# A change to a kernel

A Trainium2 kernel in Tile. Each change is traced through the code before it is run; then its result is given, and at the end why.

## The inputs

From the reference program:

~~~python
D_MODEL = 1024
BATCH = 1
SEQ = 512
DEPTH = 1
DEC_BATCH = 8
DEC_SEQ = 1
PAST_LEN = 4096
PAGE_SIZE = 128
GM_WIDTH = D_MODEL
GM_GROUPS = 4
GM_GROUP_DIM = GM_WIDTH // GM_GROUPS
GM_CHUNK = 128
RET_HEADS = 4
RET_DK = D_MODEL // RET_HEADS
RET_DV = 2 * RET_DK
RET_QK = RET_HEADS * RET_DK
RET_V = RET_HEADS * RET_DV
RET_CHUNK = 128
ROPE_BASE = 10000.0
D_FF = 4 * D_MODEL
EPS = 1e-6
IN_WIDTH = 2 * GM_WIDTH + 2 * RET_QK + 2 * RET_V + 2 * D_MODEL
SPLITS = [GM_WIDTH, 2 * GM_WIDTH, 2 * GM_WIDTH + RET_QK, 2 * GM_WIDTH + 2 * RET_QK,
          2 * GM_WIDTH + 2 * RET_QK + RET_V, 2 * GM_WIDTH + 2 * RET_QK + 2 * RET_V]
kernel_name = "hybrid_gmlp_retention_decoder_step"
_first_inputs = setup_inputs
_narrow_inputs = setup_inputs
~~~

The reference program's inputs, by name, type and shape:

~~~text
x_prompt: float32 [1, 512, 1024]
x_sample: float32 [8, 1, 1024]
state_ret: float32 [1, 8, 4, 256, 512]
norm_mix_g: float32 [1, 1024]
w_in: float32 [1, 1024, 10240]
b_gate: float32 [1, 2048]
gm_ln_g: float32 [1, 1024]
gm_ln_b: float32 [1, 1024]
gm_w_s: float32 [1, 4, 128, 128]
gm_b_s: float32 [1, 4, 128]
w_proj_gm: float32 [1, 1024, 1024]
w_proj_ret: float32 [1, 2048, 1024]
w_out: float32 [1, 1024, 1024]
norm_ffn_g: float32 [1, 1024]
w_up: float32 [1, 1024, 4096]
w_down: float32 [1, 4096, 1024]
norm_final_g: float32 [1024]
~~~

## The kernel

This version passes the check below. Parts that the changes do not touch are left out, as marked.

~~~python
from contextlib import ExitStack
import numpy as np
import concourse.bass as bass
import concourse.tile as tile
from concourse import mybir
from concourse._compat import with_exitstack
F32 = mybir.dt.float32
R = mybir.dt.float32r
AF = mybir.ActivationFunctionType
ALU = mybir.AluOpType
PSUM = bass.MemoryType.PSUM
DRAM = bass.MemoryType.DRAM
P = 128
DM = 1024
SEQ = 512
NS = 8
HC = 260
NH = 4
DK = 256
DV = 512
FF = 4096
EPS = 1e-6
PAST = 4096
N_WARM = 22
LA = 4
PRODS = ("1", "2", "4", "6", "5", "7", "3")
STEPS = ((4, 1, 1, 1), (2, 2, 2, 1), (2, 2, 3, 0))
PLAIN = (("a", 0, 0), ("b", 0, 128), ("c", 4, 0), ("d", 4, 128))
WHERE = {**{q: (k, c) for q, k, c in PLAIN}, "1": (0, 0), "2": (4, 0), "4": (4, 128), "7": ("s", 0), "5": ("s", 1), "6": ("s", 2), "3": ("s", 3)}
OPERAND = {"1": 0, "2": 2, "3": 3, "5": 4, "7": 5, "6": 6, "4": 7}
BANK = {"1": "A", "6": "A", "7": "A", "5": "B", "3": "B", "2": "C", "4": "D"}
NC = 8
GAPS = ((7, 7, 1, 12, 9), (7, 4, 5, 3, 4), (7, 3, 3, 5, 11), (8, 5, 14, 4, 7))
U0, V0, Q0, K0, VR0, GR0, GA0, GB0 = 0, 1024, 2048, 3072, 4096, 6144, 8192, 9216
def f32(ap):
    return ap.bitcast(F32)
def ffn_order():
    for q in "abcd":
# ... lines 39 to 51 left out
def ccols(c):
    return c // 2, (c % 2) * 128
@with_exitstack
def trunk_kernel(ctx: ExitStack, tc: tile.TileContext, t: dict, o: dict):
    nc = tc.nc
    V, S, PE, G = nc.vector, nc.scalar, nc.tensor, nc.gpsimd
    gam = [1.0 - 2.0 ** (-5.0 - h) for h in range(NH)]
    base = ctx.enter_context(tc.tile_pool(name="base", bufs=1))
    ps_mm = ctx.enter_context(tc.tile_pool(name="ps_mm", bufs=2, space=PSUM))
    psx = ExitStack()
    ps_s = psx.enter_context(tc.tile_pool(name="ps_s", bufs=1, space=PSUM))
    ps_x = psx.enter_context(tc.tile_pool(name="ps_x", bufs=2, space=PSUM))
    dram = ctx.enter_context(tc.tile_pool(name="dram", bufs=1, space=DRAM))
    h1_d = dram.tile([8, P, 2 * HC], F32, name="h1_d")
    gb_d = dram.tile([8, P, 2 * HC], F32, name="gb_d")
    row_d = [dram.tile([NS, 1024], F32, name=f"row_d{h}") for h in range(NH)]
    w_in = t["w_in"][0]
    tasks, done = [], set()
    def advance(T):
        try:
            w = next(T[0])
            T[1] = 1 if w is None else w
            return True
        except StopIteration:
            return False
    def spawn(g, now=True):
        T = [g, 1]
        if not now or advance(T):
            tasks.append(T)
    def micro():
        for T in list(tasks):
            if isinstance(T[1], int):
                T[1] -= 1
                if T[1] > 0:
                    continue
            elif not T[1]():
                continue
            if not advance(T):
                tasks.remove(T)
    def has(*keys):
        return lambda: all(k in done for k in keys)
    def until(*keys):
        n = 0
        while not has(*keys)():
            micro()
            n += 1
            assert n < 2000, [k for k in keys if k not in done]
    blocks, halves, sums_of = [], [], set()
    def add_block(src, uses):
        blocks.append(src)
        halves.extend((len(blocks) - 1, k0, c0, label) for label, k0, c0 in uses)
    def add_run(w, c, n, label, i0=0):
        for i in range(0, n, 2):
            add_block(w[:, c + 128 * i:c + 128 * (i + 2)],
                      [(f"{label}{i0 + i + j}", 4 * kh, 128 * j) for j in range(2) for kh in range(2)])
    def add_seven(src, label):
        sums_of.add(len(blocks))
        halves.extend((len(blocks), *WHERE[q], f"{label}_{q}") for q in PRODS)
        blocks.append(src)
    def add_pb(h):
        for i in range(2):
            add_block(t["w_proj_ret"][0][DV * h:DV * (h + 1), 512 * i:512 * (i + 1)],
                      [(f"pb{h}_{4 * i + j}", 0, 128 * j) for j in range(4)])
    def build_stream():
# ... lines 116 to 124 left out
        for h in range(NH):
            add_run(w_in, K0 + DK * h, 2, f"k{h}_")
            add_run(w_in, Q0 + DK * h, 2, f"q{h}_")
            add_run(w_in, VR0 + DV * h, 4, f"vr{h}_")
            add_run(w_in, GR0 + DV * h, 2, f"gr{h}_")
            if h:
                add_pb(h - 1)
            add_run(w_in, GR0 + DV * h + 256, 2, f"gr{h}_", 2)
        add_run(w_in, GB0, 8, "gb")
        add_pb(NH - 1)
# ... lines 135 to 152 left out
    for b, k0, _, _ in halves:
        reads[b] += k0 != "s"
    nth, count = [], [0] * len(blocks)
    for b, _, _, _ in halves:
        nth.append(count[b])
        count[b] += 1
    st = {"part": 0, "split": 0, "use": 0, "sums": 0, "wpool": lambda i: (base, LA + 1)}
    def load_to(n, need=0):
        while st["part"] < min(n, 4 * len(blocks)):
            i, part = divmod(st["part"], 4)
            src = blocks[i]
            kt = src.shape[0] // P
            if part == 0:
                if i >= 3 and reads[i - 3]:
                    assert i > need, i
                    return
                raw_t[i] = base.tile([P, kt, src.shape[1]], F32, tag="raw", bufs=3, name="raw")
            ks = slice(kt * part // 4, kt * (part + 1) // 4)
            nc.sync.dma_start(out=raw_t[i][:, ks], in_=src.rearrange("(k p) c -> p k c", p=P)[:, ks])
            st["part"] += 1
    def sums(b):
        while st["sums"]:
            yield
        st["sums"] = 4
        raw = raw_t[b]
        q11, q12, q21, q22 = (raw[:, k:k + 4, c:c + 128] for c in (0, 128) for k in (0, 4))
        z = sum_t[b] = st["stile"]()
        yield
        for i, x, y in ((1, q21, q22), (2, z[:, 1], q11), (0, q21, q11), (3, z[:, 2], q12)):
# ... lines 182 to 185 left out
    def split(i):
        b, k0, c0, _ = halves[i]
        load_to(4 * (b + 1), b)
        if b in sums_of and b not in sum_t:
            sum_t[b] = None
            spawn(sums(b), now=False)
        pool, bufs = st["wpool"](i)
        wh = pool.tile([P, 4, 128], R, tag="wh", bufs=bufs, name="wh")
        wl = pool.tile([P, 4, 128], R, tag="wl", bufs=bufs, name="wl")
# ... lines 195 to 202 left out
        reads[b] -= k0 != "s"
        st["sums"] -= k0 == "s"
        wt[i] = (wh, wl)
    def split_to(n):
        while st["split"] <= min(n, len(halves) - 1):
            spawn(split(st["split"]))
            st["split"] += 1
    def take(label):
        i = st["use"]
        assert halves[i][3] == label, (halves[i], label)
        split_to(i + LA)
        b, j = halves[i][0], nth[i]
        load_to(4 * (b + 2) + (-(-4 * j // (count[b] - 1)) if j else 0))
        while i not in wt:
            micro()
        st["use"] += 1
        return wt.pop(i)
    def prod(ps, w2, j, k, x2, hhs, first, last):
        (wh, wl), (xh_, xl_) = w2, x2
        for q, (w, x) in enumerate(((wh, xh_), (wh, xl_), (wl, xh_))):
            for hh in hhs:
                PE.matmul(ps[:, hh, :HC], lhsT=w[:, j, :], rhs=x[:, k, hh, :],
                          start=(first and q == 0), stop=(last and q == 2))
    def half(ps, label, x2, k0, first, last, need=None):
        w2 = take(label)
        for j in range(4):
            micro()
            if need is not None:
                until((need, k0 + j))
            prod(ps, w2, j, k0 + j, x2, (0, 1), first and j == 0, last and j == 3)
    def mm_tile():
        return ps_mm.tile([P, 2, 512], F32, tag="mm", name="mm")
    def x_tile():
        return ps_x.tile([P, 4, 128], F32, tag="x", name="xps")
    def item(label, x2, need=None, ps=None):
        ps = mm_tile() if ps is None else ps
        half(ps, label, x2, 0, True, False, need)
        half(ps, label, x2, 4, False, True, need)
        return ps
    def tmp():
        return base.tile([P, 2, HC], F32, tag="tmp", bufs=4, name="tmp")
    def tmp4():
        r = base.tile([P, 2 * HC], F32, tag="m4", bufs=2, name="tmp4")
        return r[:, :512].rearrange("p (a b) -> p a b", a=4)
    def hilo(oh, ol, src):
        S.activation(out=oh, in_=src, func=AF.Copy)
        yield
        V.tensor_tensor(out=ol, in0=src, in1=f32(oh), op=ALU.subtract)
    def flat(z):
        return z.rearrange("p h c -> p (h c)")
    def hs8(z):
        return z.rearrange("p (h s) -> p h s", h=2)
    def halves_of(pt):
        return pt.rearrange("p (h a) b -> p h (a b)", h=2)
    gm = ExitStack()
    xp = ExitStack()
    xpool = xp.enter_context(tc.tile_pool(name="xpool", bufs=1, side="right"))
    gpool = gm.enter_context(tc.tile_pool(name="gpool", bufs=1))
    ident = base.tile([P, P], F32, name="ident")
    xT = gpool.tile([P, 8, 2, HC], F32, tag="gu", name="xT")
    vec = base.tile([P, 40], F32, name="vec")
    src0 = blocks[0].rearrange("(k p) c -> p k c", p=P)
    raw0 = raw_t[0] = base.tile([P, 8, 256], F32, tag="raw", bufs=3, name="raw")
    st["part"] = 4
    def x_in(a, b):
        nc.sync.dma_start(out=xT[:, a:b], in_=t["xT"][:, a:b])
    def w_in0(a, b):
        nc.sync.dma_start(out=raw0[:, a:b], in_=src0[:, a:b])
# ... lines 271 to 282 left out
    ones = base.tile([P, P], F32, name="ones")
    V.memset(ones, 1.0)
    warm = ones.bitcast(mybir.dt.bfloat16)
    neghalf = base.tile([P, 8], F32, name="neghalf")
    G.memset(neghalf, -0.5)
    S.activation(out=neghalf, in_=neghalf, func=AF.Copy)
    ps_w = ps_s.tile([P, 2, 512], F32, tag="st", name="ps_w")
    for i in range(N_WARM):
        PE.matmul(ps_w[:, i % 2, :256], lhsT=warm[:, :P], rhs=warm, start=True, stop=True)
    xh = xpool.tile([P, 8, 2, HC], R, name="xh")
    xl = xpool.tile([P, 8, 2, HC], R, name="xl")
    X = (xh, xl)
    fw = [(base.tile([P, 4, 128], R, tag="wh", bufs=LA + 1, name="wh"),
           base.tile([P, 4, 128], R, tag="wl", bufs=LA + 1, name="wl")) for _ in range(4)]
    st["split"] = st["use"] = 4
    reads[0] = 0
    def first_split(k0, n):
        for j in range(2):
            wh, wl = fw[2 * (k0 // 4) + j]
            ks = slice(k0 % 4, k0 % 4 + n)
            src = raw0[:, k0:k0 + n, 128 * j:128 * (j + 1)]
            S.activation(out=wh[:, ks], in_=src, func=AF.Copy)
            V.tensor_tensor(out=wl[:, ks], in0=src, in1=f32(wh[:, ks]), op=ALU.subtract)
# ... lines 306 to 313 left out
    cbig = base.tile([P, 544], F32, name="cbig")
# ... lines 315 to 319 left out
    sel = base.tile([P, 8], R, name="sel")
    cosr = xpool.tile([P, 2, HC], F32, name="cosr")
    sinr = xpool.tile([P, 2, HC], F32, name="sinr")
    nc.scalar.dma_start(out=cosr, in_=t["c_cos"])
    nc.scalar.dma_start(out=sinr, in_=t["c_sin"])
    def rsqrt_mean(dst, src, scale, n=P):
        V.tensor_scalar(out=dst, in0=src, scalar1=scale, scalar2=EPS, op0=ALU.mult, op1=ALU.add)
        G.tensor_tensor(out=dst, in0=dst, in1=neghalf[:n, :dst.shape[-1]], op=ALU.pow)
    def bcast_rows(rs, out, lag, banks):
        dg = base.tile([P, 2 * HC], F32, tag="m4", bufs=2, name="dg")
        for c in range(4):
            V.tensor_scalar(out=dg[:, 128 * c:128 * (c + 1)], in0=ident, scalar1=rs[:, c:c + 1], scalar2=None,
                            op0=ALU.mult)
        V.tensor_scalar(out=dg[:NS, 512:520], in0=ident[:NS, :NS], scalar1=rs[:NS, 4:5], scalar2=None, op0=ALU.mult)
        yield lag
        pa, pb = banks()
# ... lines 336 to 340 left out
    rb = base.tile([P, 2, HC], F32, tag="rb", name="rb")
    def x_banks():
        return [x_tile().rearrange("p a b -> p (a b)") for _ in range(2)]
    rst = base.tile([P, 5], F32, name="rst")
    def token_rsqrt(pool, sq, key, lag, banks):
        rs = rst
        sqs = pool.tile([P, 8], F32, name="sqs")
        V.memset(rs, 1.0)
        V.tensor_copy(out=hs8(sqs), in_=sq[:, :, 256:HC])
        yield lag[0]
        pt, _ = banks()
# ... lines 352 to 355 left out
        yield
        V.tensor_copy(out=rs[:, 0:4], in_=pt[:, 0:4])
        V.tensor_copy(out=rs[:NS, 4:5], in_=pt[:NS, 4:5])
        rsqrt_mean(rs, rs, 1.0 / DM)
        yield lag[1]
        yield from bcast_rows(rs, rb, lag[2], banks)
        done.add(key)
    def x_norm():
        sq = gpool.tile([P, 2, HC], F32, tag="sw", name="xsq")
        for k in range(8):
            z = sq if k == 0 else tmp()
            S.activation(out=z, in_=xT[:, k], func=AF.Square)
            if k:
                yield 2
                V.tensor_tensor(out=sq, in0=sq, in1=z, op=ALU.add)
        yield from token_rsqrt(gpool, sq, "rb", (4, 2, 3), x_banks)
        yield 9
        V.tensor_tensor(out=cosr, in0=cosr, in1=rb, op=ALU.mult)
        V.tensor_tensor(out=sinr, in0=sinr, in1=rb, op=ALU.mult)
        S.activation(out=sel, in_=cbig[:, 536:544], func=AF.Copy)
        V.tensor_tensor(out=kd, in0=kd, in1=rst[:, 0:4].unsqueeze(1).to_broadcast([P, NH, 4]), op=ALU.mult)
    def scaled(ps):
        z = tmp()
        V.tensor_tensor(out=z, in0=ps[:, :, :HC], in1=rb, op=ALU.mult)
        return z
    smpv = gpool.tile([P, 8, 8], F32, name="smpv")
    lngb = gpool.tile([P, 2, DM], F32, tag="ln", name="lngb")
    lng, lnb = lngb[:, 0], lngb[:, 1]
    bsb = gpool.tile([P, 4, 128], F32, tag="bsb", name="bsb")
    w00 = gpool.tile([P, 4], F32, name="w00")
    ws2 = gpool.tile([P, 4, 2, 128], R, tag="ws2", name="ws2")
    GM = {}
    def ws_prep():
        yield has("rb")
        nc.scalar.dma_start(out=lng, in_=t["gm_ln_g"][0:1, :].to_broadcast([P, DM]))
        nc.scalar.dma_start(out=lnb, in_=t["gm_ln_b"][0:1, :].to_broadcast([P, DM]))
# ... lines 392 to 394 left out
        wsn = flat(gpool.tile([P, 2, HC], F32, tag="sw", name="wsn"))[:, :512].rearrange("p (g i) -> p g i", g=4)
# ... lines 396 to 403 left out
    def v_task(m, ps):
        if m < 2:
            z = gpool.tile([P, 2, 2, HC], F32, tag="xg", bufs=2, name="vraw")[:, 0]
            S.copy(out=z, in_=ps[:, :, :HC])
        yield has("rb")
        if m == 0:
            GM["vtok"] = gpool.tile([P, 4, DM], F32, tag="vtok", name="vtok")
        if m < 2:
            V.tensor_tensor(out=z, in0=z, in1=rb, op=ALU.mult)
        else:
            z = scaled(ps)
        yield
        S.activation(out=z, in_=z, func=AF.Gelu_apprx_tanh)
        yield 3
        V.tensor_copy(out=hs8(smpv[:, m, :]), in_=z[:, :, 256:HC])
        pt = x_tile()
        for c in range(4):
            hh, off = ccols(c)
            PE.transpose(pt[:, c, :], z[:, hh, off:off + 128], ident)
        yield
        (S.copy if m % 2 else V.tensor_copy)(out=GM["vtok"][:, :, 128 * m:128 * (m + 1)], in_=pt)
        done.add(("v", m))
    spawn(x_norm(), now=False)
    ps0, ps1 = mm_tile(), mm_tile()
    for k in range(8):
        micro()
        for m, ps in ((0, ps0), (1, ps1)):
            prod(ps, fw[2 * (k // 4) + m], k % 4, k, X, (0, 1), k == 0, k == 7)
        if k == 3:
            split_to(4)
    spawn(v_task(0, ps0))
    spawn(v_task(1, ps1))
    spawn(ws_prep(), now=False)
    for m in range(2, 8):
        ps = item(f"v{m}", X, ps=ps_s.tile([P, 2, 512], F32, tag="st", name="ps_v2") if m == 2 else None)
        spawn(v_task(m, ps))
    vnh = gpool.tile([P, 4, DM], R, tag="vnh", name="vnh")
    vnl = gpool.tile([P, 4, DM], R, tag="vnl", name="vnl")
    gu = gpool.tile([P, 8, 2, HC], F32, tag="gu", name="gu")
    al = gpool.tile([P, 8, 2, HC], R, name="al")
    mixs = gpool.tile([P, 8, 8], F32, name="mixs")
    mv = gpool.tile([P, 5, 2], F32, name="mv")
    gvs = gpool.tile([NS, DM], F32, tag="vs", name="gvs")
    def ln(src, c, n):
        junk = gpool.tile([P, 2, 2, HC], F32, tag="xg", bufs=2, name="junkl").rearrange("p a h c -> p (a h c)")[:n, :DM]
        mu, rs = mv[:n, c, 0:1], mv[:n, c, 1:2]
        S.activation(out=junk, in_=src, func=AF.Copy, accum_out=mu)
        yield
        V.tensor_scalar(out=mu, in0=mu, scalar1=-1.0 / DM, scalar2=None, op0=ALU.mult)
        yield
        S.activation(out=junk, in_=src, func=AF.Square, bias=mu, accum_out=rs)
        V.scalar_tensor_tensor(out=src, in0=src, scalar=mu, in1=lng[:n], op0=ALU.add, op1=ALU.mult)
        yield 5
        rsqrt_mean(rs, rs, 1.0 / DM, n)
        yield 3
        V.scalar_tensor_tensor(out=src, in0=src, scalar=rs, in1=lnb[:n], op0=ALU.mult, op1=ALU.add)
        yield
        if c < 4:
            yield from hilo(vnh[:, c, :], vnl[:, c, :], src)
            done.add(("vn", c))
            return
        G.dma_start(out=o["gm_v"].rearrange("l s o d -> (l s o) d"), in_=src)
        yield 5
        pt = x_tile()
        pv = pt[:, 0, :64].rearrange("p (k s) -> p k s", k=8)
        for k in range(8):
            PE.transpose(pv[:, k, :], src[:, 128 * k:128 * (k + 1)], ident[:NS, :NS])
        yield 14
        for g in range(4):
            V.tensor_scalar(out=mixs[:, 2 * g:2 * g + 2, :], in0=pv[:, 2 * g:2 * g + 2, :],
                            scalar1=w00[:, g:g + 1], scalar2=bsb[:, g, 0:1], op0=ALU.mult, op1=ALU.add)
        done.add("mixs")
    def ln_all():
        yield has(*[("v", m) for m in range(8)])
        vtok = GM["vtok"]
        spawn(ln(vtok[:, 0, :], 0, P))
        yield
        for j in range(2):
            pt = x_tile()
            for k in range(4):
                PE.transpose(pt[:NS, k, :], smpv[:, 4 * j + k, :], ident)
            yield
            S.copy(out=gvs[:, 512 * j:512 * (j + 1)], in_=pt[:NS].rearrange("p a b -> p (a b)"))
        yield 5
        spawn(ln(vtok[:, 1, :], 1, P))
        yield 8
        spawn(ln(gvs, 4, NS))
        yield 12
        spawn(ln(vtok[:, 2, :], 2, P))
        yield 8
        spawn(ln(vtok[:, 3, :], 3, P))
    def gating_all():
        yield has("ws", "mixs", *[("vn", c) for c in range(4)])
        yield
        GM["ah"] = gpool.tile([P, 8, 2, HC], R, tag="vtok", name="ah")
        for ct in range(8):
            yield has(("u", ct))
            g = ct // 2
            m4 = tmp4()
            pw = ps_s.tile([P, 2, 512], F32, tag="st", name="ps_g") if ct % 2 else None
            for hh in range(2):
                pt = x_tile().rearrange("p (a l) b -> p a l b", a=2) if pw is None else \
                    pw[:, hh].rearrange("p (a l b) -> p a l b", a=2, l=2)
                for a in range(2):
                    c = 2 * hh + a
                    cs = slice(128 * ct, 128 * (ct + 1))
                    PE.matmul(pt[:, a], lhsT=vnh[:, c, cs], rhs=ws2[:, g], start=True, stop=False,
                              skip_group_check=True)
                    PE.matmul(pt[:, a, 0], lhsT=vnl[:, c, cs], rhs=ws2[:, g, 0], start=False, stop=True,
                              skip_group_check=True)
                yield 2
                if pw is None:
                    z = m4[:, 2 * hh:2 * hh + 2]
                    S.copy(out=z, in_=pt[:, :, 1])
                    V.tensor_tensor(out=z, in0=pt[:, :, 0], in1=z, op=ALU.add)
            if pw is not None:
                pv = pw.rearrange("p h (a l b) -> p (h a) l b", a=2, l=2)
                S.copy(out=m4, in_=pv[:, :, 1])
                V.tensor_tensor(out=m4, in0=pv[:, :, 0], in1=m4, op=ALU.add)
            spawn(gate_evac(ct, g, m4))
    def gate_evac(ct, g, m4):
        V.tensor_tensor(out=m4, in0=m4, in1=bsb[:, g, :].unsqueeze(1).to_broadcast([P, 4, 128]), op=ALU.add)
        a = gu[:, ct]
        V.tensor_tensor(out=a[:, :, 256:HC], in0=a[:, :, 256:HC], in1=hs8(mixs[:, ct, :]), op=ALU.mult)
        V.tensor_tensor(out=a[:, :, 0:256], in0=a[:, :, 0:256], in1=halves_of(m4), op=ALU.mult)
        yield 8
        yield from hilo(GM["ah"][:, ct], al[:, ct], a)
        done.add(("a", ct))
    def u_task(m, ps):
        z = scaled(ps)
        yield 4
        S.activation(out=gu[:, m], in_=z, func=AF.Gelu_apprx_tanh)
        done.add(("u", m))
    spawn(ln_all(), now=False)
    spawn(gating_all(), now=False)
    for m in range(8):
        spawn(u_task(m, item(f"u{m}", X)))
    def ga_task(m, ps):
        if m % 2 == 0:
            GM["gaz"] = gpool.tile([P, 2, 2, HC], F32, tag="xg", bufs=2, name="gaz")
        z = GM["gaz"][:, m % 2]
        V.tensor_tensor(out=z, in0=ps[:, :, :HC], in1=rb, op=ALU.mult)
        GM["ga", m] = z
        yield 8
        S.activation(out=z, in_=z, func=AF.Sigmoid, bias=b_gate[:, m:m + 1])
        done.add(("ga", m))
    def pa_task(m, y):
        z = GM["ga", m]
        yield has(("ga", m))
        V.tensor_tensor(out=z, in0=z, in1=y, op=ALU.mult)
        G.dma_start(out=h1_d[m], in_=flat(z))
    def a_sums():
        yield has(*[("a", m) for m in range(8)])
        th, tl = (gpool.tile([P, 15, HC], R, tag=n, name=n) for n in ("vnh", "vnl"))
        tx = gpool.tile([P, 2, HC], R, tag="sw", name="tx")
        g16 = gu.rearrange("p k h c -> p (k h) c")
        GM["t"] = lambda k, i: (tx[:, 0], tx[:, 1]) if 4 * k + i == 15 else (th[:, 4 * k + i], tl[:, 4 * k + i])
        for k in range(4):
            yield
            r = gpool.tile([P, 3, HC], F32, tag="ws2", name="ar")
            r3 = gpool.tile([P, 1, HC], F32, tag="bsb", name="ar3")
# ... lines 565 to 578 left out
    def a_snap(b, q, src):
        yield
        z = GM["snap", b, q] = gpool.tile([P, HC], F32, tag={"6": "ws2", "5": "bsb"}.get(q, "vs"), name="asnap")
        S.copy(out=z, in_=src)
        done.add(("asnap", b, q))
# ... lines 584 to 596 left out
    def pa_product(b, q):
# ... lines 598 to 602 left out
        ps = GM[b, tag]
        wh, wl = take(f"pa{b}_{q}")
        for k in range(4):
            if k % 2 == 0:
                micro()
            if op > 3:
                until(("at", k))
                xh_, xl_ = GM["t"](k, op - 4)
            else:
                xh_, xl_ = (z[:, k + 4 * (op // 2), op % 2] for z in (GM["ah"], al))
            for n, (w, x) in enumerate(((wh, xh_), (wh, xl_), (wl, xh_))):
                PE.matmul(ps, lhsT=w[:, k, :], rhs=x, start=(q in "1524" and k + n == 0), stop=(k == 3 and n == 2),
                          skip_group_check=True)
        done.add(("pa", b, q))
        if q in "1657":
            spawn(a_snap(b, q, ps))
    def ga_items(a, n):
        for m in range(a, a + n):
            spawn(ga_task(m, item(f"ga{m}", X)))
    st["stile"] = lambda: gpool.tile([P, 4, 4, 128], F32, tag="ln", name="sums")
    ga_items(0, 4)
    until(("a", 0))
    spawn(a_sums(), now=False)
    for m in range(2):
        spawn(pa_task(m, item(f"pa{m}", (GM["ah"], al), "a")[:, :, :HC]))
    for b in range(1, 4):
        if b < 3:
            ga_items(2 * b + 2, 2)
        for q in PRODS:
            pa_product(b, q)
        until(("pae", b))
    while len(tasks):
        micro()
    gm.close()
    late = ctx.enter_context(tc.tile_pool(name="late", bufs=1))
    acc = late.tile([P, 8, 2, HC], F32, tag="acc", name="pbacc")
    hs = ExitStack()
    hp = hs.enter_context(tc.tile_pool(name="hp", bufs=1))
    state = t["state_ret"][0]
    rT = {}
    def rot():
        return hp.tile([P, 2, HC], F32, tag="rot", bufs=4, name="rot")
    def pb_items(h):
        until(("rs", h), *[("r", h, e) for e in range(4)])
        for m in range(8):
            ps = mm_tile()
            half(ps, f"pb{h}_{m}", rT[h], 0, True, True)
            yield m, ps
        done.add(("pb", h))
    class Head:
        pass
    def rope_first(ps):
        a, b = rot(), rot()
        V.tensor_tensor(out=a, in0=ps[:, :, :HC], in1=cosr, op=ALU.mult)
        V.tensor_tensor(out=b, in0=ps[:, :, :HC], in1=sinr, op=ALU.mult)
        return a, b
    def rope_second(ps, a, b):
        c, d = rot(), rot()
        V.tensor_tensor(out=c, in0=ps[:, :, :HC], in1=sinr, op=ALU.mult)
        V.tensor_tensor(out=d, in0=ps[:, :, :HC], in1=cosr, op=ALU.mult)
        V.tensor_tensor(out=a, in0=a, in1=c, op=ALU.subtract)
        V.tensor_tensor(out=b, in0=b, in1=d, op=ALU.add)
    def make_head(h):
        H = Head()
        g = gam[h]
        H.smp = hp.tile([P, 8, 8], F32, tag="smp", bufs=2, name="smp")
        H.ot = {}
        H.sp = {}
        def samp_cols(j, z):
            V.tensor_copy(out=hs8(H.smp[:, j, :]), in_=z[:, :, 256:HC])
        def k_task(ps, a, b):
            rope_second(ps, a, b)
            yield has(("step", h - 1, 3)) if h else 1
            H.kh = hp.tile([P, 2, 2, HC], R, tag="vkh", name="kh")
            H.kl = hp.tile([P, 2, 2, HC], R, tag="vkl", name="kl")
            H.kth = hp.tile([P, 4, DK], R, tag="kth", name="kth")
            H.ktl = hp.tile([P, 4, DK], R, tag="ktl", name="ktl")
# ... lines 680 to 696 left out
        def q_task(ps, a, b):
            rope_second(ps, a, b)
            yield
            H.q = hp.tile([P, 2, 4, 2, 128], R, tag="q", name="q")
# ... lines 701 to 728 left out
            H.sh = hp.tile([P, 4, 128], R, tag="sh", name="sh")
            H.sl = hp.tile([P, 4, 128], R, tag="sl", name="sl")
            yield from hilo(H.sh, H.sl, m4)
            done.add(("s", h))
        def v_task(e, ps):
            z = tmp()
            S.copy(out=z, in_=ps[:, :, :HC])
            yield
            V.tensor_tensor(out=hs8(H.smp[:, 4 + e, :]), in0=z[:, :, 256:HC], in1=rb[:, :, 256:HC], op=ALU.mult)
            done.add(("vs", h, e))
            yield
            yield has(("s", h))
            if e == 0:
                H.vh = hp.tile([P, 4, DV], R, tag="vkh", name="vh")
                H.vl = hp.tile([P, 4, DV], R, tag="vkl", name="vl")
            pt = x_tile()
            for c in range(4):
                hh, off = ccols(c)
                PE.transpose(pt[:, c, :], z[:, hh, off:off + 128], ident)
            yield
            es = slice(128 * e, 128 * (e + 1))
            yield from hilo(H.vh[:, :, es], H.vl[:, :, es], pt)
            done.add(("vt", h, e))
        def o_norm(c, po):
            ss = hp.tile([P, 1], F32, tag="ss", bufs=2, name="ss")
            ob = hp.tile([P, DV], F32, tag="ob", bufs=4, name="ob")
            S.activation(out=ob, in_=po, func=AF.Square, accum_out=ss)
            S.activation(out=ob, in_=po, func=AF.Copy)
            yield
            V.tensor_scalar(out=ss, in0=ss, scalar1=og2[:, h:h + 1], scalar2=EPS, op0=ALU.mult, op1=ALU.add)
            G.tensor_tensor(out=ss, in0=ss, in1=neghalf[:, 0:1], op=ALU.pow)
            yield
            V.tensor_scalar(out=ss, in0=ss, scalar1=og[:, h:h + 1], scalar2=None, op0=ALU.mult)
            yield
            S.activation(out=ob, in_=ob, func=AF.Copy, scale=ss)
            H.ot[c] = ob
            done.add(("o", h, c))
        def steps():
            yield has(("kt", h), ("s", h), *[("vt", h, e) for e in range(4)])
            yield 2
            st_ps = ps_s.tile([P, 2, DV], F32, tag="st", name="st_ps")
            Sh = Sl = None
            for c in range(4):
                hh, off = ccols(c)
                po = x_tile().rearrange("p a b -> p (a b)")
                mms = [(H.sh[:, c, :], H.vh[:, c, :]), (H.sh[:, c, :], H.vl[:, c, :]), (H.sl[:, c, :], H.vh[:, c, :])]
                if c:
                    for d in range(2):
                        qh, ql = H.q[:, d, c, 0], H.q[:, d, c, 1]
                        mms += [(qh, Sh[:, d, :]), (ql, Sh[:, d, :]), (qh, Sl[:, d, :])]
                for n, (a, b) in enumerate(mms):
                    PE.matmul(po, lhsT=a, rhs=b, start=(n == 0), stop=(n == len(mms) - 1))
                spawn(o_norm(c, po))
                yield
                for d in range(2):
                    ks = slice(128 * d, 128 * (d + 1))
                    for n, (a, b) in enumerate(((H.kth, H.vh), (H.kth, H.vl), (H.ktl, H.vh))):
                        PE.matmul(st_ps[:, d, :], lhsT=a[:, c, ks], rhs=b[:, c, :],
                                  start=(c == 0 and n == 0), stop=(c == 3 and n == 2), skip_group_check=True)
                done.add(("step", h, c))
                yield
                if c < 3:
                    Sh = hp.tile([P, 2, DV], R, tag="Sh", name="Sh")
                    Sl = hp.tile([P, 2, DV], R, tag="Sl", name="Sl")
                    dec = float(g ** (128 * (c + 1)))
                    for d in range(2):
                        S.activation(out=Sh[:, d], in_=st_ps[:, d], func=AF.Copy, scale=dec)
                        yield
                        V.scalar_tensor_tensor(out=Sl[:, d], in0=st_ps[:, d], scalar=dec, in1=f32(Sh[:, d]),
                                               op0=ALU.mult, op1=ALU.subtract)
                    yield 3
                else:
                    dec = float(g ** 511)
                    for d in range(2):
                        fin = base.tile([P, 2 * HC], F32, tag="m4", bufs=2, name="fin")
                        S.activation(out=fin[:, :DV], in_=st_ps[:, d, :], func=AF.Copy, scale=dec)
                        G.dma_start(out=o["new_p"][0, 0, h, 128 * d:128 * (d + 1), :], in_=fin[:, :DV])
                        yield 14
        def gr_task(e, ps):
            z = scaled(ps)
            yield
            sg = rot()
            S.activation(out=sg, in_=z, func=AF.Silu)
            yield
            if e == 0:
                H.sgs = hp.tile([P, 4, 2, 4], F32, tag="sgs", bufs=2, name="sgs")
            V.tensor_copy(out=H.sgs[:, e], in_=sg[:, :, 256:HC])
            done.add(("sgs", h, e))
            yield has(*([("pb", h - 1)] if h else []), *[("o", h, c) for c in range(4)])
            yield 3
            if h not in rT:
                rT[h] = (hp.tile([P, 4, 2, HC], R, tag="rh", name="rh"),
                         hp.tile([P, 4, 2, HC], R, tag="rl", name="rl"))
            rh, rl = rT[h]
            pt = x_tile()
            for c in range(4):
                PE.transpose(pt[:, c, :], H.ot[c][:, 128 * e:128 * (e + 1)], ident)
            yield
            z = sg[:, :, 0:256]
            V.tensor_tensor(out=z, in0=halves_of(pt), in1=z, op=ALU.mult)
            yield
            yield from hilo(rh[:, e, :, 0:256], rl[:, e, :, 0:256], z)
            done.add(("r", h, e))
        sview = state[:, h].rearrange("s (b i) e -> s b i e", i=16)
        oview = o["new_s"][0][:, h].rearrange("s (b i) e -> s b i e", i=16)
        def sp_load(i):
            if i < 16:
                H.sp[i] = hp.tile([P, DV], F32, tag="sp", bufs=5, name="sp")
                nc.sync.dma_start(out=H.sp[i], in_=sview[:, :, i, :])
        def samples():
            yield has(*([("rs", h - 1)] if h else []), *[("vs", h, e) for e in range(4)])
            yield 3
            for j in range(2):
# ... lines 842 to 846 left out
                srow = hp.tile([NS, 512], F32, tag="os", bufs=1, name="srow")
# ... lines 848 to 853 left out
            qp = hp.tile([P, 16], F32, tag="qp", bufs=2, name="qp")
            kp = hp.tile([P, 16], F32, tag="kp", bufs=2, name="kp")
            vp = hp.tile([P, DV], F32, tag="vp", name="vp")
            so = hp.tile([P, DV], F32, tag="so", name="so")
# ... lines 858 to 863 left out
            for i in range(16):
# ... lines 865 to 873 left out
                else:
                    V.scalar_tensor_tensor(out=so, in0=sp, scalar=qp[:, i:i + 1], in1=so, op0=ALU.mult, op1=ALU.add)
                yield st["gap"] - 2
                sp_load(i + 3)
            soh, sol = (hp.tile([P, DV], R, tag=tag, bufs=n, name="so2") for tag, n in (("vp", 1), ("sp", 5)))
# ... lines 879 to 884 left out
            ss = hp.tile([P, 1], F32, tag="ss", bufs=2, name="ss_s")
            os_ = hp.tile([NS, DV], F32, tag="os", bufs=1, name="os_")
# ... lines 887 to 899 left out
            yield
            rs = tmp4()[:, 0, :32].rearrange("p (e s) -> p e s", e=4)
            for hh in range(2):
                z = rs[:, :, 4 * hh:4 * hh + 4]
                V.tensor_tensor(out=z, in0=pv[:, :, 4 * hh:4 * hh + 4], in1=H.sgs[:, :, hh], op=ALU.mult)
            yield
            for hh in range(2):
                yield from hilo(rh[:, :, hh, 256:HC], rl[:, :, hh, 256:HC], rs[:, :, 4 * hh:4 * hh + 4])
            done.add(("rs", h))
        H.k_task, H.q_task, H.v_task, H.gr_task = k_task, q_task, v_task, gr_task
        H.steps, H.samples = steps, samples
        return H
    def acc_task(h, m, ps):
        if h == 1:
            S.copy(out=acc[:, m], in_=ps[:, :, :HC])
        else:
            V.tensor_tensor(out=acc[:, m], in0=acc[:, m], in1=ps[:, :, :HC], op=ALU.add)
    for h in range(NH):
        H = make_head(h)
        st["gap"] = GAPS[h][0]
        a, b = rope_first(item(f"k{h}_0", X))
        spawn(H.k_task(item(f"k{h}_1", X), a, b))
        spawn(H.samples(), now=False)
        spawn(H.steps(), now=False)
        a, b = rope_first(item(f"q{h}_0", X))
        spawn(H.q_task(item(f"q{h}_1", X), a, b))
        st["gap"] = GAPS[h][1]
        for e in range(4):
            spawn(H.v_task(e, item(f"vr{h}_{e}", X)))
        st["gap"] = GAPS[h][2]
        for e in range(4):
            if h and e == 2:
                st["gap"] = GAPS[h][3]
                for m, ps in pb_items(h - 1):
                    acc_task(h, m, ps)
                st["gap"] = GAPS[h][4]
            spawn(H.gr_task(e, item(f"gr{h}_{e}", X)))
    st["gap"] = 4
    def gb_task(m, ps):
        z = scaled(ps)
        b = rot()
        nc.sync.dma_start(out=flat(b), in_=h1_d[m])
        yield 6
        S.activation(out=z, in_=z, func=AF.Sigmoid, bias=b_gate[:, 8 + m:9 + m])
        yield 7
        G.dma_start(out=gb_d[m], in_=flat(z))
        V.tensor_tensor(out=acc[:, m], in0=acc[:, m], in1=z, op=ALU.mult)
        yield 8
        V.tensor_tensor(out=acc[:, m], in0=acc[:, m], in1=b, op=ALU.add)
        done.add(("gb", m))
    for m in range(8):
        spawn(gb_task(m, item(f"gb{m}", X)))
    until(*[("gb", m) for m in range(8)])
    xp.close()
    f0s = ExitStack()
    f0 = f0s.enter_context(tc.tile_pool(name="f0", bufs=1, side="right"))
    h2 = (f0.tile([P, 8, 2, HC], R, name="hh_t"), f0.tile([P, 8, 2, HC], R, name="hl_t"))
    lds = {}
    def ld(pool, tag, i):
        a = pool.tile([P, 2, HC], F32, tag=tag, bufs=4, name="ld")
        if i < 8:
            nc.sync.dma_start(out=flat(a), in_=gb_d[i])
        else:
            nc.sync.dma_start(out=a, in_=t["xT"][:, i - 8])
        lds[i] = a
    def h_task(m, ps):
        z = lds.pop(m)
        V.tensor_tensor(out=z, in0=z, in1=ps[:, :, :HC], op=ALU.mult)
        V.tensor_tensor(out=z, in0=z, in1=acc[:, m], op=ALU.add)
        yield 9
        yield from hilo(h2[0][:, m], h2[1][:, m], z)
        done.add(("h", m))
    for i in range(3):
        ld(hp, "rot", i)
    for m, ps in pb_items(NH - 1):
        spawn(h_task(m, ps))
        if m < 5:
            ld(hp, "rot", m + 3)
    until(("h", 7))
    hs.close()
    fsm = ctx.enter_context(tc.tile_pool(name="fsm", bufs=1))
    st["stile"] = lambda: fsm.tile([P, 4, 4, 128], F32, tag="sums", name="sums")
    gps = ExitStack()
    gp = gps.enter_context(tc.tile_pool(name="gp", bufs=1))
    f0b = f0s.enter_context(tc.tile_pool(name="f0b", bufs=1, side="right"))
    XS = (gp.tile([P, 4, 8, HC], R, name="xsh"), gp.tile([P, 4, 8, HC], R, name="xsl"))
    x1 = late.tile([P, 8, 2, HC], F32, tag="acc", name="x1")
    sq = fsm.tile([P, 2, HC], F32, name="sq")
# ... lines 988 to 1002 left out
    def xs_sums():
        for k in range(4):
            yield has(("sq", k + 4))
            yield 2
            q = fsm.tile([P, 4, HC], F32, tag="xq", name="xq")
            r = fsm.tile([P, 4, HC], F32, tag="xr", name="xr")
# ... lines 1009 to 1021 left out
    spawn(xs_sums(), now=False)
    for i in range(8, 11):
        ld(f0b, "ld", i)
    for m in range(8):
        spawn(wo_task(m, item(f"wo{m}", h2, "h")))
        if m < 5:
            ld(f0b, "ld", m + 11)
    psx.close()
    ps_u = ctx.enter_context(tc.tile_pool(name="ps_u", bufs=1, space=PSUM))
    def bank(tag):
        return ps_u.tile([P, 512], F32, tag=tag, name=f"b{tag}")
    def norm_banks():
        return bank("C"), bank("D")
    def ffn_norm():
        yield has(*[("sq", m) for m in range(8)])
        yield
        yield from token_rsqrt(fsm, sq, "rb2", (4, 3, 4), norm_banks)
        f0s.close()
        F["pool"] = ctx.enter_context(tc.tile_pool(name="f1", bufs=1, side="right"))
        fin_setup(F["pool"])
        done.add("f1")
    F, U = {}, {}
    def snap(b, key, src):
        yield
        z = U[b, key] = fsm.tile([P, HC], F32, tag="snap", bufs=4, name="snap")
        S.copy(out=z, in_=src)
        done.add(("snap", b, key))
    def up_task(b):
# ... lines 1050 to 1056 left out
        if b % 2 == 0:
            yield has("f1")
            F["a", b // 2] = [F["pool"].tile([P, 4, 2, HC], R, tag=n, bufs=2, name=n) for n in ("ah2", "al2")]
# ... lines 1060 to 1063 left out
    def act_task(b, i, x, y):
        yield has("rb2")
        V.scalar_tensor_tensor(out=y, in0=x, scalar=0.0, in1=rb, op0=ALU.max, op1=ALU.mult)
        yield 2
        S.activation(out=y, in_=y, func=AF.Square)
        yield 2
        f = 2 * (b % 2) + i
        ah, al = F["a", b // 2]
        yield from hilo(ah[:, f], al[:, f], y)
        done.add(("a2", b // 2, f))
    def up_plain(q):
# ... lines 1075 to 1077 left out
        ps, w2 = U["plain", i], take(f"up0_{q}")
        for j in range(4):
            micro()
            until(("g", 4 * kh + j))
            for n, (w, x) in enumerate(((w2[0], XS[0]), (w2[0], XS[1]), (w2[1], XS[0]))):
                for hh in range(2):
                    PE.matmul(ps[:, hh, :HC], lhsT=w[:, j, :], rhs=x[:, j, 2 * kh + hh], start=(kh + j + n == 0),
                              stop=(kh == 1 and j == 3 and n == 2))
        if kh == 1:
            spawn(plain_task(i, ps), now=False)
    def plain_task(i, ps):
        yield has("f1")
        if i == 0:
            F["a", 0] = [F["pool"].tile([P, 4, 2, HC], R, tag=n, bufs=2, name=n) for n in ("ah2", "al2")]
        yield from act_task(0, i, ps[:, :, :HC], tmp())
    def up_product(b, q):
# ... lines 1094 to 1097 left out
        if first:
            if q == "1" and b > 1:
                until(("snap", b - 1, "7"))
            U[b, tag] = bank(tag)
        ps, op = U[b, tag][:, :HC], OPERAND[q]
        wh, wl = take(f"up{b}_{q}")
        for k in range(4):
            if k % 2 == 0:
                micro()
            if op > 3:
                until(("xs", k))
            xh_, xl_ = XS[0][:, k, op], XS[1][:, k, op]
            for n, (w, x) in enumerate(((wh, xh_), (wh, xl_), (wl, xh_))):
                PE.matmul(ps, lhsT=w[:, k, :], rhs=x, start=(first and k + n == 0), stop=(k == 3 and n == 2),
                          skip_group_check=True)
        done.add(("u", b, q))
        if q in "1657":
            spawn(snap(b, q, ps))
    def down_task(m, ps):
        yield
        V.tensor_tensor(out=x1[:, m], in0=x1[:, m], in1=ps[:, :, :HC], op=ALU.add)
    def fin_setup(pool):
        F["sq"] = pool.tile([P, 2, HC], F32, name="fin_sq")
        F["z"] = pool.tile([P, 2, HC], F32, name="fin_z")
        F["rs"] = pool.tile([P, 2, 3], F32, name="rs3")
    def fin_task(m, ps, hh):
        x = x1[:, m, hh]
        V.tensor_tensor(out=x, in0=x, in1=ps, op=ALU.add)
        yield
        z = F["sq"][:, hh] if m == 0 else F["z"][:, hh] if m == 7 else tmp()[:, 0]
        S.activation(out=z, in_=x, func=AF.Square)
        if 0 < m < 7:
            yield
            V.tensor_tensor(out=F["sq"][:, hh], in0=F["sq"][:, hh], in1=z, op=ALU.add)
        done.add(("fin", m, hh))
    cols = (slice(0, 128), slice(128, 256), slice(HC - 128, HC))
    def fin_norm(hh):
# ... lines 1135 to 1149 left out
        if hh == 0:
            yield
        rs = F["rs"][:, hh, :]
        for a, b in ((rs[:, 0:2].unsqueeze(2), za[:, :, 0:1]), (rs[:, 2:3], pts[2])):
            V.tensor_scalar(out=a, in0=b, scalar1=1.0 / DM, scalar2=EPS, op0=ALU.mult, op1=ALU.add)
        done.add(f"sums{hh}")
        G.tensor_tensor(out=rs, in0=rs, in1=neghalf[:, :3], op=ALU.pow)
        if hh:
            while rest:
# ... lines 1159 to 1161 left out
        dg = base.tile([P, 2 * HC], F32, tag="m4", bufs=2, name="dg2")[:, :HC]
        for q, n in enumerate((128, 128, 4)):
            V.tensor_scalar(out=dg[:, 128 * q:128 * q + n], in0=ident[:, 128 - n:], scalar1=rs[:, q:q + 1],
                            scalar2=None, op0=ALU.mult)
        if hh == 0:
# ... lines 1167 to 1177 left out
    def fin_pair(hh, m, pb):
        for i in (m, m + 1):
            y = x1[:, i, hh]
            V.scalar_tensor_tensor(out=y, in0=y, scalar=g_fin[:, i:i + 1], in1=pb, op0=ALU.mult, op1=ALU.mult)
        q = nc.scalar if m % 4 else nc.sync
        q.dma_start(out=o["yT"][:, m:m + 2, hh], in_=x1[:, m:m + 2, hh])
    spawn(ffn_norm(), now=False)
    n_last = len(halves) - 8
    for kind, c, q in ffn_order():
        if kind == "u":
            up_product(c, q) if c else up_plain(q)
        elif c < NC - 1:
            until(*[("a2", c, k) for k in range(4)])
            ps = mm_tile()
            half(ps, f"dn{c}_{q}", F["a", c], 0, True, True)
            spawn(down_task(q, ps))
    gps.close()
    wp = ctx.enter_context(tc.tile_pool(name="wp", bufs=1))
    st["wpool"] = lambda i: (base, LA + 1) if i < n_last + 4 else (wp, 4)
    spawn(fin_norm(0), now=False)
    spawn(fin_norm(1), now=False)
    ww = {}
    for hh in range(2):
        for m in range(8):
# ... lines 1202 to 1206 left out
            for i, k in enumerate((0, 1, 3, 2)):
                if k % 2 == 0:
                    micro()
                until(("a2", NC - 1, k))
                for n, (w, x) in enumerate(((wh, ah), (wh, al), (wl, ah))):
                    PE.matmul(ps, lhsT=w[:, k, :], rhs=x[:, k, hh, :], start=(i + n == 0), stop=(i == 3 and n == 2))
            spawn(fin_task(m, ps, hh))
    while tasks:
        micro()
def constants():
# ... lines 1217 to 1232 left out
    for s in range(NS):
        tab[16 * s:16 * (s + 1), 536 + s] = 1.0
    return {"c_ident": np.eye(P, dtype=np.float32), "c_tab": tab.astype(np.float32),
            "c_cos": np.cos(ang).astype(np.float32), "c_sin": np.sin(ang).astype(np.float32)}
_INS = ["x_prompt", "x_sample", "state_ret", "norm_mix_g", "w_in", "b_gate", "gm_ln_g", "gm_ln_b", "gm_w_s", "gm_b_s",
        "w_proj_gm", "w_proj_ret", "w_out", "norm_ffn_g", "w_up", "w_down", "norm_final_g"]
_OUTS = [("yT", (P, 8, 2, HC)), ("new_p", (1, 1, NH, DK, DV)), ("new_s", (1, NS, NH, DK, DV)),
         ("gm_v", (1, NS, 1, DM))]
def layout(inputs):
    a = {n: np.ascontiguousarray(inputs[n]) for n in _INS}
    x, xs = a["x_prompt"][0], a["x_sample"][:, 0]
    cols = np.concatenate([x[:256], xs[:4], x[256:], xs[4:]], axis=0)
    a["xT"] = np.ascontiguousarray(cols.reshape(2, HC, 8, P).transpose(3, 2, 0, 1))
    vecs = np.concatenate([a["norm_mix_g"][0], a["norm_ffn_g"][0], a["b_gate"][0], a["norm_final_g"]]).reshape(40, P)
    a["vecs"] = np.ascontiguousarray(vecs.T)
    a["wsT"] = np.ascontiguousarray(a["gm_w_s"][0].transpose(2, 0, 1))
    a.update(constants())
    return a
def _build(arrays):
    import concourse.bacc as bacc
    nc = bacc.Bacc("TRN2", target_bir_lowering=False, num_devices=1)
    t = {}
    for name, a in arrays.items():
        t[name] = nc.dram_tensor(f"in_{name}", a.shape, mybir.dt.from_np(a.dtype), kind="ExternalInput").ap()
    o = {name: nc.dram_tensor(f"out_{name}", shape, F32, kind="ExternalOutput").ap() for name, shape in _OUTS}
    with tile.TileContext(nc) as tc:
        with tc.manual_schedule():
            trunk_kernel(tc, t, o)
    return nc
def kernel(**inputs):
    from concourse.bass_utils import run_bass_kernel_spmd
    arrays = layout(inputs)
    nc = _build(arrays)
    r = run_bass_kernel_spmd(nc, [{f"in_{n}": a for n, a in arrays.items()}], core_ids=[0])
    out = {n: r.results[0][f"out_{n}"] for n, _ in _OUTS}
    rows = np.ascontiguousarray(out["yT"].transpose(2, 3, 1, 0)).reshape(2, HC, DM)
    y_p, y_s = (np.ascontiguousarray(z) for z in (rows[:, :256], rows[:, 256:]))
    return (y_p.reshape(1, SEQ, DM), y_s.reshape(NS, 1, DM), out["new_p"], out["new_s"], out["gm_v"])
~~~

## The check

Each version is built for the chip and then run in the instruction-level simulator with its race detector on. The run must end, and the outputs must be finite and agree with the reference within bounds. A version can fail by a data race, a semaphore race, a deadlock, NaN or inf, wrong values, a read of memory that it has not written, or a refusal by the build. The simulator fills memory that was never written with NaN and refuses most reads of bytes that still belong to an earlier tile. Tile gives a tile its slot at its first write; tiles of one tag take their slots in the order in which the code first writes them, while other ready work may be reordered; a deadlock over slots is found when the kernel is built. The race detector takes semaphore waits and drains, with what follows from them, as order. Queue order serves between TensorE's matmuls and transposes, except in the row-tile case below; on another engine it does not order a compute instruction's write after an earlier compute instruction's read, whatever the distance. It also counts as data races, when nothing orders them, two engines on one PSUM bank and 32-partition quadrant, reads included; two matmuls from different row tiles of one tiling mode into one bank and quadrant; and two Pool instructions in which different Q7 cores both read or both write the same 16 partitions, the cores being counted from each operand's start partition. A wait on an engine's compute instruction covers its earlier compute instructions. Most reads of SBUF or PSUM bytes last written under another tensor's name are refused, padding included.

## Change 1, to the kernel above

~~~diff
--- before.py
+++ after.py
@@ -233,7 +233,11 @@
     def mm_tile():
         return ps_mm.tile([P, 2, 512], F32, tag="mm", name="mm")
     def x_tile():
+        turn["n"] = (turn["n"] + 1) % turn["of"]
+        if turn["n"] == 2:
+            return ps_s.tile([P, 2, 512], F32, tag="st", name="xps3")[:, 0].rearrange("p (a b) -> p a b", a=4)
         return ps_x.tile([P, 4, 128], F32, tag="x", name="xps")
+    turn = {"n": 0, "of": 2}
     def item(label, x2, need=None, ps=None):
         ps = mm_tile() if ps is None else ps
         half(ps, label, x2, 0, True, False, need)
@@ -437,6 +441,8 @@
     for m in range(2, 8):
         ps = item(f"v{m}", X, ps=ps_s.tile([P, 2, 512], F32, tag="st", name="ps_v2") if m == 2 else None)
         spawn(v_task(m, ps))
+        if m == 3:
+            turn["of"] = 3
     vnh = gpool.tile([P, 4, DM], R, tag="vnh", name="vnh")
     vnl = gpool.tile([P, 4, DM], R, tag="vnl", name="vnl")
     gu = gpool.tile([P, 8, 2, HC], F32, tag="gu", name="gu")
@@ -495,6 +501,7 @@
     def gating_all():
         yield has("ws", "mixs", *[("vn", c) for c in range(4)])
         yield
+        turn["of"] = 2
         GM["ah"] = gpool.tile([P, 8, 2, HC], R, tag="vtok", name="ah")
         for ct in range(8):
             yield has(("u", ct))
@@ -634,6 +641,7 @@
     while len(tasks):
         micro()
     gm.close()
+    turn["of"] = 3
     late = ctx.enter_context(tc.tile_pool(name="late", bufs=1))
     acc = late.tile([P, 8, 2, HC], F32, tag="acc", name="pbacc")
     hs = ExitStack()
@@ -766,6 +774,7 @@
         def steps():
             yield has(("kt", h), ("s", h), *[("vt", h, e) for e in range(4)])
             yield 2
+            turn["of"] = 2
             st_ps = ps_s.tile([P, 2, DV], F32, tag="st", name="st_ps")
             Sh = Sl = None
             for c in range(4):
@@ -803,6 +812,8 @@
                         fin = base.tile([P, 2 * HC], F32, tag="m4", bufs=2, name="fin")
                         S.activation(out=fin[:, :DV], in_=st_ps[:, d, :], func=AF.Copy, scale=dec)
                         G.dma_start(out=o["new_p"][0, 0, h, 128 * d:128 * (d + 1), :], in_=fin[:, :DV])
+                        if d:
+                            turn["of"] = 3
                         yield 14
         def gr_task(e, ps):
             z = scaled(ps)
@@ -933,7 +944,10 @@
                 for m, ps in pb_items(h - 1):
                     acc_task(h, m, ps)
                 st["gap"] = GAPS[h][4]
-            spawn(H.gr_task(e, item(f"gr{h}_{e}", X)))
+            ps = item(f"gr{h}_{e}", X)
+            if h and e == 1:
+                until(("rs", h - 1))
+            spawn(H.gr_task(e, ps))
     st["gap"] = 4
     def gb_task(m, ps):
         z = scaled(ps)
~~~

### Trace

1. The diff, hunk by hunk.
- Hunk 1: `x_tile` gains a counter `turn`. When `n` reaches 2 it returns bank 0 of a new `ps_s` tile, tag "st" (bufs=1, 2 banks), viewed `[P,4,128]`. Otherwise it returns a `ps_x` tile (bufs=2, 1 bank each). `turn` starts as n=0, of=2.
- Hunk 2: after item v3 is spawned, `turn["of"] = 3`.
- Hunk 3: `gating_all` sets it back to 2 before its `ps_g` tiles, tag "st".
- Hunk 4: after `gm.close()`, 3.
- Hunk 5: `steps` sets 2 before `st_ps`, tag "st".
- Hunk 6: after the d=1 `fin` copy, 3.
- Hunk 7: in the head loop, `until(("rs", h - 1))` at e==1, between the item gr and its spawn.

2. Space and form. PSUM holds 2x2 banks "mm", 2 banks "st" and 2x1 banks "x", which is 8 of 8. No pool grows. The new view is 512 fp32 in one bank, `[P,4,128]`, and `x_banks` flattens it to `[P,512]` as before. `turn` is defined before any call of `x_tile`. Shapes and engines are legal. With of=2 the counter takes 1, 0, 1, 0 and never reaches 2. If it stands at 2 when `of` drops to 2, the next value is (2+1)%2 = 1. The "st" branch is therefore reached only under of=3, at every third call.

3. Who holds "st" when hunk 2 opens it? `ps_w` held it for the warm matmuls. Then `ps_v2` takes it: `item(f"v{m}", X, ps=ps_s.tile(... name="ps_v2") if m == 2`. For m=2, `v_task` makes no early copy (`if m < 2:` guards that). It does `yield has("rb")` and then `z = scaled(ps)`, which is `V.tensor_tensor(out=z, in0=ps[:, :, :HC], in1=rb, ...)`. The only read of `ps_v2` thus needs `rb` already written. Question: can an `x_tile` on "st" be written before `rb` exists?

4. Before "rb", the printed callers of `x_tile` are in `x_norm`, through `x_banks`: once in `token_rsqrt` (`pt, _ = banks()`) and once in `bcast_rows` (`pa, pb = banks()`), two calls each. The `v_task`s and `ws_prep` wait for "rb". The moment of the second pair has to be counted in `micro()` calls.

5. Clock of `x_norm`, spawned with now=False (counter 1):
- micro 1: squares of k=0 and k=1, `yield 2`.
- micros 3, 5, 7, 9, 11, 13: k=2 to k=7.
- micro 15: last add, entry to `token_rsqrt`, `yield lag[0]` with lag (4, 2, 3).
- micro 19: first `banks()`. n goes 0 to 1 to 0 under of=2, both from `ps_x`.
- the printed `yield`: micro 20, the `rs` copies and `rsqrt_mean`, `yield lag[1]` = 2.
- micro 22: `bcast_rows` builds `dg`, `yield lag` = 3.
- micro 25: `pa, pb = banks()`.
Lines 352 to 355 are left out. A yield in them could only move this later.

6. Clock of the main program. The k loop calls `micro()` once per k: micros 1 to 8. Each `half` calls it 4 times, so v2 covers 9 to 16 and v3 covers 17 to 24. Hunk 2 sets of=3 right after micro 24. Item v4 starts, and its first `micro()` is number 25. The second `banks()` therefore runs under of=3: n goes 0 to 1 (`pa` on "x") and then to 2 (`pb` on "st").

7. Could extra micros bring the call forward? `take` has `while i not in wt: micro()`. Split 4 is spawned at k==3 and has micros 5 to 8 before its take. Splits 5 to 8 are spawned at take 4, and split 5 has micros 9 to 12. Split 6 has eight, split 7 twelve. Lines 195 to 202 of `split` are left out, so its number of yields is not shown. If split 4 or 5 needs more than four micros, one extra micro would put the second `banks()` inside v3, still under of=2. Nothing printed calls for that: these are not "s" halves with a wait on sums, and what is known of the work is a high part and a low part. The count of 25 against 24 is therefore close and rests on this.

8. Consequence of `pb` on "st". The slot has bufs=1, and a new tile's first write waits for the release of `ps_v2`, whose release depends on all its accessors. One of those is the VectorE multiply in `scaled`, which reads `rb`. `rb` is the `out` of `bcast_rows(rs, rb, lag[2], banks)`. Lines 336 to 340 are left out, but `dg` carries 520 columns and a bank holds 512 fp32 values, so a full `rb` needs both banks. The chain is: PE write of `pb` waits for VectorE's read of `ps_v2`; that read waits for `rb`; `rb` waits for the contents of `pb`. `done.add("rb")` is only trace-time state and releases no slot. No order of engines breaks this ring.

9. The same place in the earlier code: `pa` and `pb` took the two "x" slots, whose only earlier reads, those of `pt` by `V.tensor_copy(out=rs...)`, do not need `rb`. That ring was absent, and v3 and v4 sat in the two "mm" slots until `rb` came.

10. The rest, briefly. If step 8 did not hold, the later `v_task` transposes on "st" come after `scaled(ps_v2)` in the trace, since m=2 resumes on "rb" at once and the x tiles follow `yield 3`. Under of=3 the x tiles draw on three slots, the two of "x" and the one of "st".
- Gating: of=2 is set before the first `ps_g`. The `mixs` tile, held over `yield 14`, has been read before "mixs" is done. Closed.
- `steps`: of=2 precedes `st_ps`. Of=3 returns only after the read of `st_ps[:, 1]` has been traced, and d=0's earlier still. Closed for one head. The next head's `steps` sets 2 again before its own tile.
- Hunk 7: the wait for ("rs", h-1) at e==1 comes before the one in `pb_items(h - 1)` at e==2. `samples` of h-1 waits on ("rs", h-2) and ("vs", h-1, e), all from earlier work, so it ends. Its left-out lines 887 to 899 are not judged.

11. Weighing. The finding of steps 6 and 8 comes first in the kernel: a ring over the single "st" slot between `ps_v2`, `rb` and `pb`, the same on every schedule once the count stands. The doubt is the hidden yields of `split`, which could shift the count by one. The forecast is a deadlock over slots, found when the kernel is built.

Verdict before the run: it deadlocks (chance of passing: 27 in 100).

### Result

The version deadlocked.

~~~text
DeadlockException: Deadlock detected!
Tile xps3_472 (needed by I-474, InstMatmult from kernel.py::341) is waiting for a slot of tag 'st' of pool 'ps_s' (bufs=1); all of that tag's slots are held by ps_v2_301.
Tile raw_838 (needed by I-839, InstDMACopy from kernel.py::171) is waiting for a slot of tag 'raw' (without tag= or offset=, a tile's tag is its name) of pool 'base' (bufs=3); all of that tag's slots are held by raw_356, raw_522, raw_692.
If the tiles on a line above must be live at the same time, raise bufs= for their tag or give some of them another tag.
  line 1279, in kernel: nc = _build(arrays)
  line 1272, in _build: with tile.TileContext(nc) as tc:
~~~

## Trying a fix

Step 8 found it: xps3_472, needed by I-474, is `pb`, kept out of "st" (bufs=1) by ps_v2_301. Hunk 2's `if m == 3:` opens the branch too early. The repair must open it only once `scaled(ps)` for m=2 is traced; `v_task` is the place independent of counts.

~~~diff
--- before.py
+++ after.py
@@ -417,4 +417,6 @@
         else:
             z = scaled(ps)
+            if m == 2:
+                turn["of"] = 3
         yield
         S.activation(out=z, in_=z, func=AF.Gelu_apprx_tanh)
@@ -442,6 +444,4 @@
         ps = item(f"v{m}", X, ps=ps_s.tile([P, 2, 512], F32, tag="st", name="ps_v2") if m == 2 else None)
         spawn(v_task(m, ps))
-        if m == 3:
-            turn["of"] = 3
     vnh = gpool.tile([P, 4, DM], R, tag="vnh", name="vnh")
     vnl = gpool.tile([P, 4, DM], R, tag="vnl", name="vnl")
~~~

Both pairs from `x_banks` now come under of=2 and take "x" slots, so `rb` needs nothing from "st". The first later "st" tile follows the only read of `ps_v2`. No space is added. The remaining risk is a second fault in the heads: a left-out part of `samples` may hold an "st" tile when `st_ps` is first written, which the first deadlock would have hidden. That weighs moderately. Chance of passing: 77 in 100.

The patched version passed the check.

That the patched version built shows that no slot ring remains in the order in which Tile placed its instructions; it was not run on a chip. The patch removes the ring and gives up only the third slot until `scaled(ps)` for m=2. "must open it only once" is too strong: opening after `done.add("rb")` would serve too. That `xps3_472` "is `pb`" rested on left-out lines. No run tested the switches in the heads alone.

## Why change 1 failed

The deciding rule, given with the check, is that a tile takes its slot at its first write and a cycle over slots is found at build. Before the change `x_banks` drew both pairs from tag "x", whose earlier readers there do not need `rb`, so nothing that led to `rb` waited for the holder of "st".

On a chip. The build stops while the instructions are being ordered, so no program exists and nothing reaches a chip.

The trace in hindsight. Steps 5 and 6 decided it by counting `micro()` calls to 25 against 24, and step 8 closed the ring; all three hold on a recount.

Two points rested on left-out lines: step 7 on the number of yields in `split`, and step 8 on the claim that `rb` needs both banks. The result settles them as far as needed: a matmul's tile waited for "st" while `ps_v2` held it. Step 10 named no second fault, and the patched version, which keeps the later switches, showed none in its run.

To carry over. When a helper starts to draw from another pool's tag part of the time, find who holds that slot at the first such draw, and check whether any access to the holder that is still to come needs, directly or through other tiles, what the new tile is used to compute. Count the scheduler steps between the switch and each pending caller.
